# A change to a kernel

A Trainium2 kernel in raw Bass. Each change is traced through the code before it is run; then its result is given, and at the end why.

## The inputs

From the reference program:

~~~python
D_MODEL = 1024
BATCH = 1
SEQ = 512
DEPTH = 1
D_MIX = 2 * D_MODEL
SSD_INNER = D_MIX // 2
SSD_HEAD_DIM = 64
SSD_HEADS = SSD_INNER // SSD_HEAD_DIM
SSD_GROUPS = 2
SSD_HEADS_PER_GROUP = SSD_HEADS // SSD_GROUPS
SSD_STATE = 128
CONV_WIDTH = 4
CONV_DIM = SSD_INNER + 2 * SSD_GROUPS * SSD_STATE
CHUNK = 128
POOL_WINDOWS = (2, 4, 8, 16)
POOL_WIDTH = D_MIX - SSD_INNER
POOL_GROUP_DIM = POOL_WIDTH // len(POOL_WINDOWS)
IN_PROJ_DIM = SSD_INNER + CONV_DIM + SSD_HEADS + POOL_WIDTH
MEM_LEN = 256
XATTN_HEADS = 4
XATTN_HEAD_DIM = D_MODEL // XATTN_HEADS
D_FF = int(math.ceil((8 * D_MODEL / 3) / 256) * 256)
EPS = 1e-6
DEPTH_2 = 2
N_A_LAYERS = DEPTH_2 // 2
N_B_LAYERS = DEPTH_2 - N_A_LAYERS
HEAD_DIM = 64
SB_HEADS = D_MODEL // HEAD_DIM
NSA_HEADS = D_MODEL // HEAD_DIM
NSA_KV_GROUPS = 4
NSA_HPG = NSA_HEADS // NSA_KV_GROUPS
CMP_LEN = 32
CMP_STRIDE = 16
CMP_HIDDEN = 256
SEL_LEN = 64
SEL_TOPK = 16
WINDOW = 512
D_FF_2 = 4 * D_MODEL
ROPE_THETA = 500000.0
def setup_inputs(seed=0):
    out = dict(first_inputs(seed))
    for name, value in second_inputs(seed + 1).items():
        if name != "x":
            out[name + "_2"] = value
    return out
def setup_inputs(seed=0):
    import zlib
    import numpy as np
    out = dict(_drawn_inputs(seed))
    spreads = {}
    factors = {'conv_b': 2.851,
     'd_skip': 6.62,
     'ssd_norm': 4.462,
     'pool_scale': 4.826,
     'xattn_norm': 8.0,
     'mem_norm': 8.0,
     'ffn_norm': 4.197,
     'kv_norm_2': 8.0,
     'cmp_pos_2': 2.78,
     'nsa_gate_b_2': 7.194,
     'final_norm_2': 2.87}
    for name, (base, spread) in spreads.items():
        noise = np.random.default_rng([zlib.crc32(name.encode()), seed]).standard_normal(out[name].shape)
        drawn = base * np.exp(spread * noise) if base else spread * noise
        out[name] = __import__('jax').numpy.asarray(drawn.astype(out[name].dtype))
    for name, factor in factors.items():
        out[name] = (out[name] * factor).astype(out[name].dtype)
    return out
~~~

## The kernel

This version passes the check below. Parts that the changes do not touch are left out, as marked.

~~~python
import concourse.bass as bass
from concourse import mybir
import numpy as np
F = mybir.dt.float32
I32 = mybir.dt.int32
R = mybir.dt.float32r
BF = mybir.dt.bfloat16
ALU = mybir.AluOpType
ACT = mybir.ActivationFunctionType
AX = mybir.AxisListType
S, D, ML = 512, 1024, 256
NEG = -1.0e30
# ... lines 13 to 29 left out
def constants():
# ... lines 31 to 57 left out
    for base in (0, 64):
        for o, sign in ((0, -1), (8, 1)):
            rc[base + o:base + o + 8] = np.cos(ang)
            rs[base + o:base + o + 8] = sign * np.sin(ang)
# ... lines 62 to 123 left out
        self.preload_act_table_set = e.preload_act_table_set if e else self.skip
class Pool(Engine):
    def __init__(self, e=None):
        super().__init__(e)
        self.tensor_tensor = e.tensor_tensor if e else self.skip
        self.tensor_scalar = e.tensor_scalar if e else self.skip
class Sync(Engine):
    def __init__(self, e=None):
        super().__init__(e)
        self.dma_start = e.dma_start if e else self.skip
class Buf:
    def __init__(self, t, *freed):
        self.t, self.freed = t, list(freed)
class Ring:
    def __init__(self, bufs):
        self.bufs, self.i = bufs, 0
    def next(self):
        b = self.bufs[self.i % len(self.bufs)]
        self.i += 1
        return b
class Pair:
    def __init__(self, hi, lo):
        self.hi, self.lo = hi, lo
def program(nc, A, cols_d, const_d, out_d):
    NR, NH = 5, 4
    base = [(nc.sbuf_base + 63) // 64 * 64]
    limit = nc.sbuf_usable_end
    def size(shape, dt=F):
        n = 4 if dt != BF else 2
        for x in shape[1:]:
            n *= x
        return (n + 63) // 64 * 64
    def sb(name, shape, dt=F):
        t = nc.alloc_sbuf_tensor_at(name, shape, dt, offset=base[0])
        base[0] += size(shape, dt)
        assert base[0] <= limit, (name, base[0], limit)
        return t
    class Phase:
        def __init__(self, at, tag):
            self.at, self.tag = at, tag
        def sb(self, name, shape, dt=F):
            t = nc.alloc_sbuf_tensor_at(f"{self.tag}_{name}", shape, dt, offset=self.at)
            self.at += size(shape, dt)
            assert self.at <= limit, (name, self.at, limit)
            return t
    cols = sb("cols", [128, NCOLS])
    cst = sb("cst", [128, CONST["TRI"][0]])
    maskb = sb("maskb", [128, 4, 128], BF)
    Ib = sb("Ib", [128, 128], BF)
    small = sb("small", [128, 64])
# ... lines 174 to 179 stand in the diff
    X = Pair(sb("XH", [128, 8, S], R), sb("XL", [128, 8, S], R))
    RS0 = base[0]
    rs = sb("rs", [128, S])
    acc = Buf(sb("acc", [128, S]))
    sqr = Ring([Buf(sb(f"sq{i}", [128, S])) for i in range(2)])
    tmp = Ring([Buf(sb(f"tmp{i}", [128, S])) for i in range(4)])
    nrms = sb("nrms", [128, 80])
    sb_small = sb("sb_small", [128, 64])
    PH0 = base[0]
    XB = Pair(*(Phase(PH0 + 4 * 8 * S * i, f"xb{i}").sb("x", [128, 8, S], R) for i in range(2)))
    PS = [Buf(nc.alloc_psum_tensor(f"ps{i}", [128, 512], F)) for i in range(8)]
    psr = Ring(PS[0:7])
    NB = PS[7]
    lanes = pe_, v_, a_, g_, s_ = [Lane() for _ in range(5)]
    marks = []
    def mark(lane, name, by=1):
        marks.append(Mark(lane, nc.alloc_semaphore(name), by))
        return marks[-1]
    w_in = [mark(s_, f"weights_in_{i}", 16) for i in range(NR)]
    x_in = [mark(s_, f"x_in_{n}", 16) for n in range(4)]
    eye_in, cols_in = mark(a_, "eye_in", 16), mark(a_, "params_in", 16)
    cst_in, masks_in = mark(s_, "constants_in", 16), mark(s_, "masks_in", 16)
    mem_in, cmp_in, out_done = mark(s_, "mem_in", 16), mark(s_, "cmp_in", 16), mark(s_, "out_done", 16)
    swapped = [mark(s_, f"swapped_{i}", 16) for i in range(2)]
    w_hi, w_lo = mark(a_, "weights_hi"), mark(v_, "weights_lo")
    x_hi, x_lo = mark(a_, "x_hi"), mark(v_, "x_lo")
    h_new, v_made = mark(v_, "h_new"), mark(v_, "dve_made")
    a_made, g_made = mark(a_, "act_made"), mark(g_, "pool_made")
    act_squared = mark(a_, "act_squared")
    proj, turned = mark(pe_, "projected"), mark(pe_, "turned")
    summed, scored, mixed = mark(pe_, "summed"), mark(pe_, "scored"), mark(pe_, "mixed")
    def col(name, k, n=1, p=128):
        at, _ = COLS[name]
        return cols[0:p, at + k:at + k + n]
    def con(name, p0=0, p1=128, a=0, b=None):
        at, w = CONST[name]
        return cst[p0:p1, at + a:at + (w if b is None else b)]
    use = {}
    def plan(buf, ev, *freed):
        assert ev not in use, ev
        use[ev] = (buf.t, buf.freed)
        buf.freed = list(freed)
    def take(e, ev):
        t, freed = use[ev]
        for m, key in freed:
            e.wait_ge(*m.at(*key))
        return t
    def got(ev):
        return use[ev][0]
    def fence(e, stage):
# ... lines 230 to 252 left out
        before = pairs_of.get("last")
# ... lines 254 to 312 left out
            if g == 1 and not gated:
                jobs += pair(g, c) + pair(g, c + 2) + downs(0, 0, 8)
            else:
                jobs += pair(g, c) + downs(g - 1, 0, 4) + pair(g, c + 2) + downs(g - 1, 4, 8)
        return jobs + downs(last, 0, 8)
    def ffn_units(tag, gated, groups, up, gate, down):
        for kind, g, c in ffn_jobs(gated, groups):
            if kind in ("gate", "up"):
                w, at = gate if kind == "gate" else up
                unit(f"{tag}{kind[0]}{c}", wcols(w, at + 128 * c))
            elif kind in ("gates", "ups"):
                w, at = gate if kind == "gates" else up
                unit_pair(f"{tag}{kind[0]}p{c}", wcols(w, at + 128 * c), wcols(w, at + 128 * c + 128))
            else:
                n, c0 = groups[g], sum(groups[:g])
                if c % (8 // n) == 0:
                    unit(f"{tag}d{g}_{c // (8 // n)}", wcols(down, 128 * c, 1024 // n, 128 * c0, 128 * (c0 + n)))
    wgu = A["w_gate_up"][0]
    ffn_units("f", True, GU, (wgu, 2816), (wgu, 0), A["w_down"][0])
    sbq = A["sb_w_qkv_2"][0]
    for o in (0, 8):
        unit(f"sq{o}", wcols(sbq, 128 * o))
    for b in range(2):
        for kk in range(4):
            unit(f"sv{b}{kk}", wcols(sbq, 2048 + 512 * b, 512, 256 * kk, 256 * kk + 256))
    for c in range(1, 8):
        for o in (c, 8 + c):
            unit(f"sq{o}", wcols(sbq, 128 * o))
    for o in range(8):
        unit(f"so{o}", wcols(A["sb_w_o_2"][0], 128 * o))
    def mlp_units(tag, l):
        ffn_units(tag, False, [4] * 8, (A["mlp_w1_2"][l], 0), None, A["mlp_w2_2"][l])
    mlp_units("m", 0)
    nkv = A["nsa_w_kv_2"]
    for o in range(4):
        unit(f"nc{o}", wcols(nkv, 128 * o))
    for r in range(8):
        kind, o = r // 2 % 2, r % 2
        if r < 4:
            unit(f"nk{kind}{o}", wcols(nkv, 512 + 512 * kind + 128 * o))
        else:
            unit(f"nv{kind}{o}", wcols(nkv, 768 + 512 * kind, 256, 512 * o, 512 * o + 512))
        unit(f"c1{r // 4}{r % 4}", wcols(A["cmp_w1_2"][r // 4], 0, 256, 512 * (r % 4), 512 * (r % 4) + 512), plain=True)
    nq = A["nsa_w_q_2"][0]
    for o in range(8):
        if o == 4:
            unit("ng", wcols(nq, 1008, 64), plain=True)
            raw_done[RI["ng"]] = [(v_made, ("ngw",))]
        unit(f"nq{o}", wcols(nq, 128 * o))
# ... lines 362 to 368 stand in the diff
        return t[:, 0:k * n].rearrange("p (k n) -> p k n", k=k)
    def raw_tile(r):
        ap = RW[r]
        k, n = ap.shape[1:]
        return RAW[r % NR][:, 0:k * n].rearrange("p (k n) -> p k n", k=k)
    def wait_source(e, i):
        kind, r, _ = U[i]
        if kind == "sum":
            e.wait_ge(*g_made.at("wsum", *r))
        else:
            e.wait_ge(*w_in[r % NR].at(r))
    def source(i):
        kind, r, _ = U[i]
        if kind == "sum":
            return SU[r[1]][:, :, :]
        return raw_tile(r)[:, 1::2, :] if kind == "odd" else raw_tile(r)
    def sp_weight(e, r):
        if r >= NR:
            for m, key in raw_done[r - NR]:
                e.wait_ge(*m.at(*key))
        e.dma_start(raw_tile(r), RW[r]).then_inc(*w_in[r % NR].up(r))
    nexts = {}
    def act_weights(e, upto):
        for i in range(nexts["hi"], min(upto + 1, len(U))):
            nexts["hi"] = i + 1
            if i in plain_units:
                continue
            wait_source(e, i)
            if i >= NH:
                e.wait_ge(*proj.at("unit", i - NH))
            e.copy(shaped(WH[i % NH], i), source(i)).then_inc(*w_hi.up(i))
    def dve_weights(e, upto):
        for i in range(nexts["lo"], min(upto + 1, len(U))):
            nexts["lo"] = i + 1
            if i in plain_units:
                continue
            wait_source(e, i)
            e.wait_ge(*w_hi.at(i))
            e.tensor_tensor(shaped(WL[i % NH], i), source(i), shaped(WH[i % NH], i).bitcast(F),
                            ALU.subtract).then_inc(*w_lo.up(i))
    def pool_sums(e, name, turned):
        a, b, q0, before = pairs_of[name]
        ta, tb = raw_tile(a), raw_tile(b)
        e.wait_ge(*w_in[b % NR].at(b))
        if turned:
            e.wait_ge(*x_lo.at("t" + turned, 0))
        elif before:
            e.wait_ge(*w_lo.at(UI[before + ":12"]))
        e.tensor_tensor(SU[0][:, 0:4, :], tb[:, 0::2, :], tb[:, 1::2, :], ALU.add).then_inc(*g_made.up())
        e.wait_ge(*g_made.now())
        e.wait_ge(*w_in[a % NR].at(a))
        e.tensor_tensor(SU[0][:, 4:8, :], SU[0][:, 0:4, :], ta[:, 0::2, :], ALU.subtract).then_inc(
            *g_made.up("wsum", name, 0))
        if turned:
            e.wait_ge(*x_lo.at("t" + turned, 1))
        elif before:
            e.wait_ge(*w_lo.at(UI[before + ":43"]))
        e.tensor_tensor(SU[1][:, 4:8, :], ta[:, 0::2, :], tb[:, 0::2, :], ALU.subtract).then_inc(*g_made.up())
        e.wait_ge(*g_made.at("wsum", name, 0))
        e.tensor_tensor(SU[1][:, 0:4, :], ta[:, 1::2, :], SU[0][:, 4:8, :], ALU.subtract).then_inc(
            *g_made.up("wsum", name, 1))
    def mm(e, out, a, b, start, stop):
        return e.matmul(out, a, b, start=start, stop=stop, skip_group_check=True)
    def project(e, name, x, tag, out, key, nk=8, c=0, k0=0, n=S, m=128):
        i = UI[name]
        e.wait_ge(*w_lo.at(i))
        wh, wl = shaped(WH[i % NH], i), shaped(WL[i % NH], i)
        for k in range(nk):
            e.wait_ge(*x_lo.at(tag, k0 + k))
            xh, xl = x.hi[:, k0 + k, 0:n], x.lo[:, k0 + k, 0:n]
            mm(e, out, wh[:, k, c:c + m], xh, k == 0, False)
            mm(e, out, wh[:, k, c:c + m], xl, False, False)
            f = mm(e, out, wl[:, k, c:c + m], xh, False, k == nk - 1)
        f.then_inc(*proj.up(*key))
        if not proj.final:
            proj.name("unit", i)
    def act_hi(e, x, tag, k, src, scale=None, n=S):
        if scale is None:
            e.copy(x.hi[:, k, 0:n], src).then_inc(*x_hi.up(tag, k))
        else:
            e.activation(x.hi[:, k, 0:n], src, ACT.Copy, scale=scale).then_inc(*x_hi.up(tag, k))
    def dve_lo(e, x, tag, k, src, scale=None, n=S):
        hi, lo = x.hi[:, k, 0:n], x.lo[:, k, 0:n]
        e.wait_ge(*x_hi.at(tag, k))
        if scale is None:
            e.tensor_tensor(lo, src, hi.bitcast(F), ALU.subtract).then_inc(*x_lo.up(tag, k))
        else:
            e.scalar_tensor_tensor(lo, src, scale, hi.bitcast(F), ALU.mult, ALU.subtract).then_inc(*x_lo.up(tag, k))
    def turns(e, out, blocks):
        for o, p, src, ident in blocks:
            f = e.transpose(out[0:p, o:o + src.shape[0]], src, ident)
        return f
# ... lines 461 to 467 stand in the diff
    def std(n):
        return nrms[:, norm_at[n]:norm_at[n] + 4]
    def inv(n):
        return nrms[:, norm_at[n] + 4:norm_at[n] + 8]
    def plan_square(n, k):
        if k == 0:
            plan(acc, ("acc", n), (summed, (n,)))
        else:
            plan(sqr.next(), ("sq", n, k), (summed, (n,)) if lone(n, k) else (g_made, ("acc", n, k)))
    def plan_squares(n):
        for k in range(8):
            plan_square(n, k)
    def lone(n, k):
        return n == "end" and k == 7
    def plan_sum(n):
        plan(NB, ("sum", n), (a_made if n != "st" else v_made, ("root", n)))
    def plan_spread(n):
        plan(NB, ("spread", n), (a_made, ("rs", n)))
        tmp.next()
    def square_of(e, n, k):
        return take(e, ("sq", n, k) if k else ("acc", n))
    def act_square(e, n, k, src):
        e.activation(square_of(e, n, k)[:, :], src, ACT.Square).then_inc(*act_squared.up(n, k))
    def pool_add(e, n, k, squared):
        if k and not lone(n, k):
            a = got(("acc", n))
            e.wait_ge(*squared.at(n, 0))
            e.wait_ge(*squared.at(n, k))
            if k > 1:
                e.wait_ge(*g_made.at("acc", n, k - 1))
            e.tensor_tensor(a[:, :], a[:, :], got(("sq", n, k))[:, :], ALU.add).then_inc(*g_made.up("acc", n, k))
    def pe_sum(e, n):
        t, a = take(e, ("sum", n)), got(("acc", n))
        e.wait_ge(*g_made.at("acc", n, 6 if n == "end" else 7))
        if n == "st":
            e.wait_ge(*g_made.at("weighted", 7))
        if n == "end":
            e.wait_ge(*act_squared.at(n, 7))
        for i in range(4):
            at = slice(128 * i, 128 * i + 128)
            if n == "st":
                mm(e, t[:, 2 * i:2 * i + 1], a[:, at], con("ONES", b=1), True, True)
                f = mm(e, t[:, 2 * i + 1:2 * i + 2], acc2[:, at], con("ONES", b=1), True, True)
            else:
                f = mm(e, t[:, i:i + 1], a[:, at], con("ONES", b=1), True, n != "end")
                if n == "end":
                    f = mm(e, t[:, i:i + 1], got(("sq", n, 7))[:, at], con("ONES", b=1), False, True)
        f.then_inc(*summed.up(n))
    def act_root(e, n):
        e.wait_ge(*summed.at(n))
# ... lines 518 to 539 left out
    xt = Phase(PH0, "p0").sb("xt", [128, 4, D])
    xv = A["x"][0].rearrange("(i p) d -> p i d", p=128)
    p0 = Phase(PH0 + 49152, "p0")
    masks = p0.sb("masks", [128, 768])
    xscr = p0.sb("xscr", [128, D])
# ... lines 545 to 560 left out
    def act_start(e):
# ... lines 562 to 566 left out
        for k in range(8):
            e.wait_ge(*turned.at("x", k))
            act_hi(e, X, "mix", k, got(("x", k))[:, :], col("mix_norm", k))
# ... lines 570 to 590 left out
    def pe_start_piece(e, k):
# ... lines 592 to 596 left out
        mm(e, t[:, :], wh[:, k, :], X.hi[:, k, :], k == 0, False)
        mm(e, t[:, :], wh[:, k, :], X.lo[:, k, :], False, False)
        f = mm(e, t[:, :], wl[:, k, :], X.hi[:, k, :], False, k == 7)
# ... lines 600 to 619 left out
    def dve_start(e):
# ... lines 621 to 626 left out
        for k in range(8):
            dve_lo(e, X, "mix", k, got(("x", k))[:, :], col("mix_norm", k))
# ... lines 629 to 644 left out
    ph = Phase(PH0, "mx")
    r1 = ph.at
    dp = Pair(ph.sb("dh", [128, 8, S], R), ph.sb("dl", [128, 8, S], R))
    ph1 = Phase(r1, "my")
    xsf = ph1.sb("xsf", [128, 8, S])
    xc = ph1.sb("xc", [128, 4, D])
# ... lines 651 to 654 left out
    yp = Pair(ph.sb("yh", [128, 4, S], R), ph.sb("yl", [128, 4, S], R))
    prev = Phase(r2, "mz").sb("prev", [128, 3, D])
# ... lines 657 to 659 left out
    early = Phase(PH0 + 4 * 8 * S * 4, "mv")
# ... lines 661 to 667 left out
    more += [Phase(r2 + 4 * 3 * D + 4 * S * i, f"mz{i}").sb("more", [128, S]) for i in range(2)]
# ... lines 669 to 780 left out
    def pe_mix_job(e, n):
# ... lines 782 to 801 left out
        else:
            project(e, name, X, "mix", t[:, :], key)
# ... lines 804 to 875 left out
    def pe_mix_piece(e, n, k0, k1):
# ... lines 877 to 880 left out
        for k in range(k0, k1):
            mm(e, t[:, :], wh[:, k, :], X.hi[:, k, :], k == 0, False)
            mm(e, t[:, :], wh[:, k, :], X.lo[:, k, :], False, False)
            f = mm(e, t[:, :], wl[:, k, :], X.hi[:, k, :], False, k == 7)
# ... lines 885 to 1039 left out
    def act_y(e, j):
        e.wait_ge(*v_made.at("y", j))
        e.wait_ge(*proj.at("piece", NZ[7], j))
        act_hi(e, X, "y", j, xsf[:, j, :], col("ssd_norm", j))
# ... lines 1044 to 1198 left out
    def dve_y(e, j):
        e.wait_ge(*v_made.at("y", j))
        dve_lo(e, X, "y", j, xsf[:, j, :], col("ssd_norm", j))
# ... lines 1202 to 1328 left out
    mst = Phase(PH0 + 92672, "mm").sb("mst", [128, 8])
    mt = Phase(PH0 + 4 * 8 * S * 4 + 8192, "mm").sb("mt", [128, 2, D])
    phm = Phase(PH0 + 4 * 8 * S * 2, "mm")
    mp = Pair(phm.sb("mh", [128, 8, ML], R), phm.sb("ml", [128, 8, ML], R))
# ... lines 1333 to 1349 left out
    def pe_out_piece(e, o, k0, k1):
# ... lines 1351 to 1354 left out
        for k in range(k0, k1):
            e.wait_ge(*x_lo.at("y", k))
            mm(e, t[:, :], wh[:, k, :], X.hi[:, k, :], k == 0, False)
            mm(e, t[:, :], wh[:, k, :], X.lo[:, k, :], False, False)
            f = mm(e, t[:, :], wl[:, k, :], X.hi[:, k, :], False, k == 7)
# ... lines 1360 to 1363 left out
    def pe_mix_out(e):
        pe_out_piece(e, 0, 0, 6)
        pe_out_piece(e, 1, 0, 2)
        for o in range(8):
            if o < 2:
                pe_out_piece(e, o, 6 - 4 * o, 8)
            else:
                t = take(e, ("ms", o))
                project(e, f"os{o}", X, "y", t[:, :], ("ms", o))
# ... lines 1373 to 1452 left out
    ph = Phase(PH0 + 2 * 4 * 8 * S + 2 * 4 * 8 * ML, "xa")
    KT = Pair(ph.sb("kh", [128, 8, ML], R), ph.sb("kl", [128, 8, ML], R))
    VT = Pair(ph.sb("vh", [128, 2, D], R), ph.sb("vl", [128, 2, D], R))
    php = Phase(PH0 + 2 * 4 * 8 * S, "xp")
    pts = Ring([Buf(Pair(php.sb(f"h{i}", [128, 2, S], R), php.sb(f"l{i}", [128, 2, S], R))) for i in range(2)])
# ... lines 1458 to 1555 left out
    def pe_xattn_out(e, o, k0, k1):
# ... lines 1557 to 1560 left out
        for k in range(k0, k1):
            e.wait_ge(*x_lo.at("xo", k))
            mm(e, t[:, :], wh[:, k, :], X.hi[:, k, :], k == 0, False)
            mm(e, t[:, :], wh[:, k, :], X.lo[:, k, :], False, False)
            f = mm(e, t[:, :], wl[:, k, :], X.hi[:, k, :], False, k == 7)
# ... lines 1566 to 1569 left out
    def pe_xattn_scores(e, n):
# ... lines 1571 to 1573 left out
        for kk in range(2):
            o = 2 * h + kk
            qh, ql = X.hi[:, o, 128 * i:128 * i + 128], X.lo[:, o, 128 * i:128 * i + 128]
# ... lines 1577 to 1596 left out
    def pe_xattn(e):
# ... lines 1598 to 1624 left out
        for o in range(3, 8):
            t = take(e, ("xoo", o))
            project(e, f"xo{o}", X, "xo", t[:, :], ("xoo", o))
        pe_.end("xa")
    def act_xattn_q(e, o):
        e.wait_ge(*v_made.at("xq", o))
        act_hi(e, X, "xq", o, got(("xqs", o))[:, :])
    def act_xattn(e):
# ... lines 1633 to 1653 left out
        for n in range(-1, 21):
# ... lines 1655 to 1672 left out
            if n >= 8 and n % 4 == 0:
                h = (n - 8) // 4
                for m in range(2):
                    e.wait_ge(*mixed.at("xv", h, m))
                    act_hi(e, X, "xo", 2 * h + m, got(("xo", h, m))[:, :])
# ... lines 1678 to 1695 left out
    def dve_xattn_ql(e, o):
        e.wait_ge(*v_made.at("xq", o))
        dve_lo(e, X, "xq", o, got(("xqs", o))[:, :])
    def dve_xattn(e):
# ... lines 1700 to 1721 left out
        for n in range(-1, 21):
            u, half = xq_of(n)
            left = 1 + (n + 1) // 2 if n % 2 and 1 <= n <= 11 else None
            if 0 <= n < 16:
                t, w = got(("xs", n)), take(e, ("xm", n))
                e.wait_ge(*scored.at("xs", n))
                e.reduce_max(w[:, 0:1], t[:, 0:ML], AX.X).then_inc(*v_made.up())
                e.wait_ge(*v_made.now())
                e.tensor_scalar(w[:, 1:2], w[:, 0:1], -1.0 / 16, None, ALU.mult).then_inc(*v_made.up("xm", n))
            if u is not None and half == 0:
                dve_weights(e, UI[f"xq{u}"] + 2)
            if n in XO_LOW_AT:
                dve_weights(e, UI[f"xo{XO_LOW_AT[n]}"])
            if left is not None:
                dve_xattn_ql(e, left)
            if 1 <= n < 17:
                b = n - 1
                w, pt = got(("xm", b)), got(("xp", b))
                e.wait_ge(*a_made.at("xe", b))
                e.reciprocal(w[:, 3:4], w[:, 2:3]).then_inc(*v_made.up())
                e.wait_ge(*v_made.now())
                e.tensor_scalar(pt[:, 0:ML], pt[:, 0:ML], w[:, 3:4], None, ALU.mult).then_inc(*v_made.up("xp", b))
            if half and u is not None:
                dve_xattn_q(e, u)
            if 2 <= n < 18:
                b = n - 2
                P_ = got(("xpts", b // 4))
                hi, lo = (x[:, :, 128 * (b % 4):128 * (b % 4) + 128] for x in (P_.hi, P_.lo))
                e.wait_ge(*x_hi.at("xpt", b))
                e.tensor_tensor(lo, got(("xt", b))[:, 0:256].rearrange("p (j t) -> p j t", j=2), hi.bitcast(F),
                                ALU.subtract).then_inc(*x_lo.up("xpt", b))
            if n >= 8 and n % 4 == 0:
                h = (n - 8) // 4
                for m in range(2):
                    dve_lo(e, X, "xo", 2 * h + m, got(("xo", h, m))[:, :])
        def out(o):
            e.wait_ge(*proj.at("xoo", o))
            e.wait_ge(*act_squared.at("xa", o))
            add_h(e, "xa", "ms", o, got(("xoo", o))[:, :])
        def low(o):
            e.wait_ge(*h_new.at("xa", o))
            dve_lo(e, XB, "ff", o, H[:, o, :], col("ffn_norm", o))
        for o in range(8):
            dve_weights(e, UI[f"xo{o}"] + 2)
            if o >= 1:
                out(o - 1)
            if o >= 2:
                low(o - 2)
        out(7)
        low(6)
        low(7)
        v_.end("xa")
    def pool_xattn(e):
        for o in range(8):
            pool_add(e, "ff", o, act_squared)
            if o in (2, 4):
                pool_combine(e, "ff", o // 2 - 1)
# ... lines 1779 to 1785 stand in the diff
    tiles = Ring([Buf(pht.sb(f"up{i}", [128, S])) for i in range(4)])
    turned_at = [t[:, :, :].rearrange("p (a k) n -> p a (k n)", k=2) for t in SU]
    turned_at += [Q4[:, :, :], tb[:, 0:2, :].rearrange("p a (b t) -> p (a b) t", b=2)]
    def act_turned_in(e, tag, k, gain):
        j = k // 2
        if k % 2 == 0 and j >= 2:
            e.wait_ge(*g_made.at("turned", tag, j - 2))
        e.activation(tb[:, k % 4, :], H[:, k, :], ACT.Copy, scale=gain).then_inc(*a_made.up("tb", tag, k))
    def pool_combine(e, tag, j):
        e.wait_ge(*a_made.at("tb", tag, 2 * j))
        e.wait_ge(*a_made.at("tb", tag, 2 * j + 1))
        b1, b2 = ([tb[:, i, 0:256], tb[:, i, 256:512]] for i in (j % 2 * 2, j % 2 * 2 + 1))
        t = [turned_at[j][:, i, :] for i in range(4)]
        e.tensor_tensor(t[0], b1[1], b1[0], ALU.subtract).then_inc(*g_made.up())
        e.wait_ge(*g_made.now())
        e.tensor_tensor(t[1], b2[1], t[0], ALU.subtract).then_inc(*g_made.up())
        n = g_made.now()
        e.tensor_tensor(t[2], b2[1], b1[1], ALU.subtract).then_inc(*g_made.up())
        e.wait_ge(*n)
        e.tensor_tensor(t[3], b2[0], t[1], ALU.subtract).then_inc(*g_made.up("turned", tag, j))
    def act_combined(e, tag, j):
        e.wait_ge(*g_made.at("turned", tag, j))
        e.copy(TT.hi[:, j, :, :], turned_at[j]).then_inc(*x_hi.up("t" + tag, j))
    def dve_combined(e, tag, j):
        e.wait_ge(*x_hi.at("t" + tag, j))
        e.tensor_tensor(TT.lo[:, j, :, :], turned_at[j], TT.hi[:, j, :, :].bitcast(F), ALU.subtract).then_inc(
            *x_lo.up("t" + tag, j))
    class Ffn:
        def __init__(self, tag, groups, norm, x, at, was, readers):
            self.tag, self.groups, self.norm, self.was, self.readers = tag, groups, norm, was, readers
            self.x = x
            ph = Phase(at, f"f{tag}")
            self.hid = [Pair(ph.sb(f"h{i}", [128, 4, S], R), ph.sb(f"l{i}", [128, 4, S], R)) for i in range(2)]
            self.jobs, self.units = ffn_jobs(tag == "f", groups), []
            for kind, g, c in self.jobs:
                if kind == "down":
                    self.units.append(f"{tag}d{g}_{c // (8 // groups[g])}")
                else:
                    self.units.append(f"{tag}{kind[0]}p{c}" if kind[-1] == "s" else f"{tag}{kind[0]}{c}")
            self.last = len(groups) - 1
            self.last_up = max(n for n, j in enumerate(self.jobs) if j[0] in ("up", "ups"))
            self.last_down = {j[1]: n for n, j in enumerate(self.jobs) if j[0] == "down"}
            self.steps = {n: [] for n in range(len(self.jobs) + 5)}
            for n, (kind, g, c) in enumerate(self.jobs):
                if kind[-1] == "s":
                    quick = kind == "gates" or self.jobs[n + 1][0] != "down" and self.jobs[n + 2][0] != "down" or g == 0
                    for step, lag in zip(("sum_b", "scale_a", "scale_b", "act_a", "act_b", "low_a", "low_b"),
                                         (1, 1, 1, 1, 1, 2, 2) if quick else (1, 1, 2, 2, 3, 3, 4)):
                        self.steps[n + lag].append((step, n))
# ... lines 1835 to 1883 left out
        def pe_pair(self, e, n):
# ... lines 1885 to 1891 left out
            def combined(i):
                def of(j):
                    e.wait_ge(*x_lo.at(t, j))
                    return TT.hi[:, j, i, :], TT.lo[:, j, i, :]
# ... lines 1896 to 1979 left out
        def act(self, e, before, after, late=None):
# ... lines 1981 to 2065 left out
        def dve(self, e, before, after, late=None):
# ... lines 2067 to 2108 left out
    def act_before_stick(e, k):
# ... lines 2110 to 2113 left out
        t = take(e, ("gx", k)) if k else acc2
        e.activation(t[:, :], H[:, k, :], ACT.Square, scale=col("first", k)).then_inc(*a_made.up("gx", k))
    def pool_weighted(e, k):
        e.wait_ge(*a_made.at("gx", k))
        if k:
            if k > 1:
                e.wait_ge(*g_made.at("weighted", k - 1))
            e.tensor_tensor(acc2[:, :], acc2[:, :], got(("gx", k))[:, :], ALU.add).then_inc(
# ... lines 2122 to 2124 left out
    def act_both(e, k):
# ... lines 2126 to 2128 left out
        act_square(e, "ns", k, H[:, k, :])
    def dve_both(e, k):
        dve_lo(e, XB, "kv", k, H[:, k, :], col("kv_norm", k))
    ph = Phase(XAT, "st")
    q_s = ph.sb("q", [128, 8, S])
    k_s = ph.sb("k", [128, 8, S])
    XO = Pair(*(Phase(XAT + 4 * 8 * S * i, f"so{i}").sb("x", [128, 8, S], R) for i in range(2)))
    ph = Phase(PH0 + 32768, "st")
    v_s = ph.sb("v", [128, 4, D])
    rs1 = Phase(PH0 + 96256, "st").sb("rs1", [128, S])
# ... lines 2139 to 2143 left out
    Lh = [Ring([Buf(ph.sb(f"Lh{j}", [128, 2, wl_[j]], R))]) for j in range(3)]
    Ll = [Ring([Buf(ph.sb(f"Ll{j}", [128, 2, wl_[j]], R))]) for j in range(3)]
    phr = Phase(RS0 + 2 * 4 * S, "sr")
    after = [(mixed, ("spread", "one"))]
# ... lines 2148 to 2480 left out
            if 0 <= n < NST:
                dve_stick_terms(e, n)
            if 1 <= n < NST + 1 and ST[n - 1][1] in (1, 2):
                dve_stick_sum(e, n - 1)
            if n >= 5 and n % 3 == 2:
                c = n // 3 - 1
                dve_lo(e, XO, "so", c, got(("so", c))[:, :])
            if n == NST:
                dve_weights(e, UI["so2"])
        v_.end("heads_st")
        fence(e, "heads_st")
        def add(o):
            e.wait_ge(*proj.at("soo", o))
            e.wait_ge(*g_made.at("fe", o))
            e.tensor_tensor(H[:, o, :], H[:, o, :], got(("soo", o))[:, :], ALU.add).then_inc(*h_new.up("st", o))
        def low(o):
            e.wait_ge(*h_new.at("st", o))
            dve_lo(e, XB, "m", o, H[:, o, :], col("ng", 8 + o))
        for o in range(8):
            dve_weights(e, UI[f"so{o}"] + 2)
            if o >= 1:
                add(o - 1)
            if o >= 2:
                low(o - 2)
        add(7)
        low(6)
        low(7)
        v_.end("st")
    def pool_stick(e):
        for n in range(NST):
            L, hi = got(("L", n)), take(e, ("Lh", n))
            for part in parts(n):
                e.wait_ge(*v_made.at("sp", n, heads_of(part)[-1]))
                e.tensor_scalar(blocks(hi, n, part), blocks(L, n, part), 1.0, 0.0, ALU.mult, ALU.add).then_inc(
                    *g_made.up("hi", n, part.start))
            if ST[n][1] in (1, 2):
                pool_stick_sum(e, n)
            if 4 <= n < 12:
                k = n - 4
                e.wait_ge(*a_made.at("first", k))
                e.wait_ge(*a_made.at("rs", "one"))
                e.tensor_tensor(H[:, k, :], H[:, k, :], rs1[:, :], ALU.mult).then_inc(*g_made.up("fe", k))
        g_.end("heads_st")
        fence(e, "heads_st")
        for o in range(8):
            pool_add(e, "m", o, act_squared)
            if o in (2, 4):
                pool_combine(e, "m", o // 2 - 1)
        g_.end("st")
        pool_combine(e, "m", 2)
# ... lines 2531 to 2537 stand in the diff
    kd = [Pair(pkh.sb(f"{w}h", [128, 4, S], R), pkl.sb(f"{w}l", [128, 4, S], R)) for w in ("ks", "kw")]
    ph = Phase(pkl.at, "ns")
    vs = [ph.sb("vs", [128, 4, 256]), ph.sb("vw", [128, 4, 256])]
    gat = ph.sb("gat", [128, 4, 48])
    kc = ph.sb("kc", [128, 4, 31])
    vc = ph.sb("vc", [128, 4, 64])
    cmpw = ph.sb("cmpw", [128, 4, 64])
    gsel = ph.sb("gsel", [128, 48])
    cp0 = [Buf(ph.sb(f"cp{m}", [128, S])) for m in range(2)]
    r3 = ph.at
    rope = ph.sb("rope", [128, 2, S])
    w2 = ph.sb("w2", [128, 2, 2, 2, 64])
    hdn = ph.sb("hdn", [128, 2, 2, 4, 32])
    cm = Ring([Buf(ph.sb(f"cw{i}", [128, 124])) for i in range(6)])
    RCt, RSt = rope[:, 0, :], rope[:, 1, :]
    phx = Phase(XAT, "nt")
    pt4 = [phx.sb(f"pts{n}", [128, 13, 128]) for n in range(4)]
    npts = [Ring([Buf(pt4[2 * i + m], (proj, ("nq", 7))) for i in range(2)]) for m in range(2)]
    cp1 = [Buf(phx.sb(f"cp{m}", [128, S]), (proj, ("nq", 7))) for m in range(2)]
    late = Buf(phx.sb("late", [128, S]), (proj, ("nq", 7)))
    ptc = Phase(RS0, "nc").sb("ptc", [128, 4, S])
    phe = Phase(r3 + 4 * 2 * S, "ne")
    over = [Buf(phe.sb(f"t{i}", [128, S]), (mixed, ("vc",))) for i in range(4)]
    beyond = [Buf(phe.sb(f"e{i}", [128, S])) for i in range(2)]
    swaps = [phe.sb(f"swap{i}", [128, S]) for i in range(2)]
    swap = Ring([Buf(t, (v_made, ("swap_zero",))) for t in swaps])
    tmp10 = Ring(beyond + over + [tmp.bufs[i] for i in (0, 3, 1, 2)])
    five5 = Ring(PS[0:5])
    scr, ptr = Ring(PS[0:4]), Ring(PS[4:6])
    PARTS = [((3, 0),), ((2, 0),), ((0, 0), (1, 128))]
    NS = [(c, part, kind) for c in range(8) for kind in range(2) for part in PARTS]
    NN = len(NS)
    CM = [(cc, m) for cc in range(2) for m in range(2)]
    NK = [(kind, o) for kind in range(2) for o in range(2)]
    NQ = [0, 1, 2, 3, 8, 4, 5, 6]
    TURN_AT = {2: 0, 17: 1}
    TURNED_AT = {3: 0, 17: 1}
    MAX_AT = {4: 0, 7: 1}
    GATE_AT = {9: (1, 0), 11: (1, 1)}
    VALUES = {0: (0,), 1: (1,), 2: (2, 3)}
    def query_unit(o):
        return "ng" if o == 8 else f"nq{o}"
    def kv_unit(r):
        return "nk%d%d" % NK[r] if r < 4 else "nv%d%d" % NK[r - 4]
    def c1_done(n):
        return proj if n % 4 == 3 else mixed
    def plan_rotate(key):
        plan(swap.next(), ("rb", *key), (g_made, ("rot", *key)))
        if key[0] == "q" and key[1] < 7:
            plan(tmp.next(), ("ra", *key), (x_lo, ("qr", key[1])))
# ... lines 2588 to 2592 left out
    def plan_nsa():
        for n in range(4):
            plan(five5.next(), ("nkv", n), (v_made, ("nc", n)))
            if n == 1:
                plan_spread("ns")
# ... lines 2598 to 2613 left out
        for t, o in enumerate(NQ):
            plan({5: PS[2], 6: PS[3]}[o] if o in (5, 6) else five5.next(), ("nq", o), (v_made, ("nq", o)))
            if o == 3:
                plan(sqr.next(), ("ngw",), (proj, ("nq", 8)))
# ... lines 2618 to 2629 left out
        plan(PS[4], ("nq", 7), (v_made, ("nq", 7)))
# ... lines 2631 to 2653 left out
        for o in range(8):
            plan(psr.next(), ("noo", o), (h_new, ("ns", o)))
# ... lines 2656 to 2665 left out
    def rotate_src(key):
        if key[0] == "q":
            return got(("q", key[1]))[:, :], ("nq", key[1])
# ... lines 2669 to 2725 left out
    def pe_cmp_scores(e, c):
# ... lines 2727 to 2729 left out
        e.wait_ge(*v_made.at("nq", c))
# ... lines 2731 to 2817 left out
    def pe_last_query(e, half):
        i = UI["nq7"]
        t = got(("nq", 7)) if half else take(e, ("nq", 7))
        e.wait_ge(*w_lo.at(i))
        wh, wl = shaped(WH[i % NH], i), shaped(WL[i % NH], i)
        for k in range(4 * half, 4 * half + 4):
            mm(e, t[:, :], wh[:, k, :], X.hi[:, k, :], k == 0, False)
            mm(e, t[:, :], wh[:, k, :], X.lo[:, k, :], False, False)
            f = mm(e, t[:, :], wl[:, k, :], X.hi[:, k, :], False, k == 7)
        if half:
            f.then_inc(*proj.up("nq", 7))
# ... lines 2829 to 2859 left out
    def pe_gates(e):
        i, t, w = UI["ng"], take(e, ("nq", 8)), gate_weights()
# ... lines 2862 to 2865 left out
        f.then_inc(*proj.up("nq", 8))
# ... lines 2867 to 2876 left out
    def pe_gates_turn(e):
        t, src = take(e, ("ngT",)), got(("ng",))
        e.wait_ge(*v_made.at("nq", 8))
# ... lines 2880 to 2882 left out
    def pe_nsa(e):
        for n in range(4):
            t = take(e, ("nkv", n))
            project(e, f"nc{n}", XB, "kv", t[:, :], ("nkv", n))
            if n == 0:
                pe_sum(e, "ns")
            if n == 1:
                pe_spread(e, "ns")
# ... lines 2891 to 2897 left out
        for t, o in enumerate(NQ):
            if o == 8:
                pe_gates(e)
            else:
                project(e, f"nq{o}", X, "nq", take(e, ("nq", o))[:, :], ("nq", o))
# ... lines 2903 to 2930 left out
        pe_.end("ns")
# ... lines 2932 to 2962 left out
    def act_nsa(e):
        fence(e, "m")
        def queries_in(k):
            act_hi(e, X, "nq", k, H[:, k, :], col("ng", 16 + k))
        for n in range(4):
            act_weights(e, UI[f"nc{n}"] + 2)
            if n == 1:
                act_root(e, "ns")
                act_rs(e, "ns", [(v_made, ("m", fm.last_up))])
            queries_in(n)
        done = 0
        for r in range(8):
# ... lines 2975 to 2984 left out
            if r == 5:
                act_tokens(e, "nv0", lambda t: vs[0][:, t, :], 256, 4, inv("ns"))
        act_tokens(e, "nv1", lambda t: vs[1][:, t, :], 256, 4, inv("ns"))
# ... lines 2988 to 3025 left out
        for o in range(8):
            act_weights(e, UI[f"no{o}"] + 2)
            if o >= 1:
                e.wait_ge(*h_new.at("ns", o - 1))
                act_hi(e, X, "n", o - 1, H[:, o - 1, :], col("ng", 24 + o - 1))
                act_square(e, "n", o - 1, H[:, o - 1, :])
                act_turned_in(e, "n", o - 1, col("ng", 24 + o - 1))
        e.wait_ge(*h_new.at("ns", 7))
        act_hi(e, X, "n", 7, H[:, 7, :], col("ng", 31))
        act_square(e, "n", 7, H[:, 7, :])
        act_turned_in(e, "n", 7, col("ng", 31))
        a_.end("ns")
    def dve_cmp_max(e, cc, m):
        t, p, w = by_head(got(("cz", cc, m))), by_head(take(e, ("cp", cc, m))), cmpw[:, 2 * cc + m, :]
        e.wait_ge(*scored.at("cz", cc, m))
        e.tensor_reduce(w[:, 0:16], t, AX.X, ALU.max).then_inc(*v_made.up("cm", cc, m))
# ... lines 3042 to 3050 left out
    def dve_cmp_gate(e, cc, m):
        p, w = by_head(got(("cp", cc, m))), cmpw[:, 2 * cc + m, :]
        e.wait_ge(*a_made.at("ce", cc, m))
        e.tensor_reduce(w[:, 16:32], p, AX.X, ALU.add).then_inc(*v_made.up())
# ... lines 3055 to 3064 left out
    def dve_nsa_scores(e, n):
        w = take(e, ("nm", n))
        for m in range(2):
            e.wait_ge(*scored.at("nz", n, m))
            for o, (i, a) in enumerate(NS[n][1]):
                r = 2 * o + m
                f = e.tensor_reduce(w[:, r:r + 1], got(("nz", n, m))[:, a:a + 128 * (i + 1)], AX.X, ALU.max, negate=True)
# ... lines 3072 to 3097 left out
    def dve_nsa(e):
        fence(e, "m")
        def queries_in(k):
            dve_lo(e, X, "nq", k, H[:, k, :], col("ng", 16 + k))
        def leave(n):
            bank = got(("nkv", n))
            e.wait_ge(*proj.at("nkv", n))
            if n < 4:
                c, g0 = n // 2, 2 * (n % 2)
                e.wait_ge(*a_made.at("rs", "ns"))
# ... lines 3108 to 3113 left out
            else:
                t = take(e, ("nk", *NK[n - 4]))
                scaled(e, "ns", t[:, :], bank).then_inc(*v_made.up("nk", *NK[n - 4]))
        def query(o):
            t = take(e, ("q", o))
            e.wait_ge(*proj.at("nq", o))
            scaled(e, "ns", t[:, :], got(("nq", o))).then_inc(*v_made.up("nq", o))
        for n in range(4):
            dve_weights(e, UI[f"nc{n}"] + 2)
            if n == 1:
                dve_inv(e, "ns")
# ... lines 3125 to 3141 left out
        def gates_in():
            t = take(e, ("ng",))
            e.wait_ge(*proj.at("nq", 8))
            e.wait_ge(*a_made.at("rs", "ns"))
            scaled(e, "ns", t[:, :], got(("nq", 8))).then_inc(*v_made.up("nq", 8))
# ... lines 3147 to 3191 left out
        for n in range(NN + 7):
            if n == 2:
                query(7)
                e.wait_ge(*v_made.at("nq", 7))
# ... lines 3196 to 3218 left out
            if n in GATE_AT:
                dve_cmp_gate(e, *GATE_AT[n])
            if n > 3 and n in TURNED_AT:
                dve_cmp_turned(e, TURNED_AT[n])
            if n >= 12 and n % 6 == 0:
                out(n // 6 - 2)
        v_.end("heads_ns")
        fence(e, "heads_ns")
        def add(o):
            e.wait_ge(*proj.at("noo", o))
            e.wait_ge(*act_squared.at("ns", o))
            e.wait_ge(*x_lo.at("nq", o))
            e.wait_ge(*x_lo.at("kv", o))
            add_h(e, "ns", "m7", o, got(("noo", o))[:, :])
        def low(o):
            e.wait_ge(*h_new.at("ns", o))
            dve_lo(e, X, "n", o, H[:, o, :], col("ng", 24 + o))
        for o in range(8):
            dve_weights(e, UI[f"no{o}"] + 2)
            if o >= 1:
                add(o - 1)
            if o >= 2:
                low(o - 2)
        add(7)
        low(6)
        low(7)
        v_.end("ns")
    def pool_nsa(e):
        fence(e, "m")
        for kind, o in NK:
            pool_rotate(e, ("k", kind, o))
        for o in range(6):
            pool_rotate(e, ("q", o))
            if o == 4:
                for m in range(2):
                    pool_cmp(e, 0, m)
        pool_rotate(e, ("q", 6))
        for n in range(NN):
            pool_nsa_scale(e, n)
            if n == 21:
                pool_rotate(e, ("q", 7))
            if n in GATE_AT:
                pool_cmp(e, *GATE_AT[n])
        g_.end("heads_ns")
        fence(e, "heads_ns")
        for o in range(8):
            pool_add(e, "n", o, act_squared)
            if o in (2, 4):
                pool_combine(e, "n", o // 2 - 1)
        g_.end("ns")
# ... lines 3269 to 3275 stand in the diff
        e.activation(hg[:, k, :], H[:, k, :], ACT.Copy, scale=col("final", k)).then_inc(*a_made.up("hg", k))
        act_square(e, "end", k, H[:, k, :])
    def dve_last(e, k):
        pass
    def pe_late(e, k):
        t = take(e, ("ht", k))
        e.wait_ge(*a_made.at("hg", k))
        turns(e, t, [(128 * i, 128, hg[:, k, 128 * i:128 * i + 128], con("I")) for i in range(4)]).then_inc(
            *turned.up("h", k))
    def act_late(e, k):
        if k % 2 == 0:
            e.wait_ge(*turned.at("h", k))
            e.copy(ot[:, :, 128 * k:128 * k + 128], got(("ht", k))[:, :].rearrange("p (i c) -> p i c", i=4)).then_inc(
                *a_made.up("ht", k))
    def dve_late(e, k):
        if k % 2:
            e.wait_ge(*turned.at("h", k))
            e.tensor_copy(ot[:, :, 128 * k:128 * k + 128],
                          got(("ht", k))[:, :].rearrange("p (i c) -> p i c", i=4)).then_inc(*v_made.up("ht", k))
    def act_final(e):
        act_root(e, "end")
        e.wait_ge(*v_made.at("inv", "end"))
        e.wait_ge(*v_made.at("ht", 7))
        e.wait_ge(*a_made.at("ht", 6))
        for i in range(4):
            e.activation(ot[:, i, 0:512], ot[:, i, 0:512], ACT.Copy, scale=inv("end")[:, i:i + 1]).then_inc(
                *a_made.up("out", i))
    def dve_final(e):
        dve_inv(e, "end")
        e.wait_ge(*v_made.at("inv", "end"))
        e.wait_ge(*v_made.at("ht", 7))
        e.wait_ge(*a_made.at("ht", 6))
        for i in range(4):
            e.tensor_scalar(ot[:, i, 512:1024], ot[:, i, 512:1024], inv("end")[:, i:i + 1], None, ALU.mult).then_inc(
                *v_made.up("out", i))
    def sp_final(e):
        for i in range(4):
            e.wait_ge(*a_made.at("out", i))
            e.wait_ge(*v_made.at("out", i))
            e.dma_start(out_d[0, 128 * i:128 * i + 128, :], ot[:, i, :]).then_inc(*out_done.up(i))
        e.wait_ge(*out_done.at(3))
    plan_start()
    plan_mix()
    plan_xattn()
    ff.plan(None)
    plan_weighted()
    plan_next("st")
    plan_stick()
    fm.plan(None)
    plan_next("ns")
    plan_nsa()
    fn.plan(plan_late)
    plan_next("end")
    def tensor_program(e):
# ... lines 3330 to 3336 left out
        fn.pe(e, pe_late)
        pe_sum(e, "end")
    def vector_program(e):
# ... lines 3340 to 3347 left out
        fn.dve(e, "ns", dve_last, dve_late)
        dve_final(e)
    def scalar_program(e):
# ... lines 3351 to 3358 left out
        fn.act(e, "ns", act_last, act_late)
        act_final(e)
    def pool_program(e):
# ... lines 3362 to 3365 left out
        fm.pool(e, "ns")
        pool_nsa(e)
        fn.pool(e, "end")
# ... lines 3369 to 3434 left out
def kernel(**inputs):
# ... lines 3436 to 3442 left out
    out = nc.dram_tensor("out_0", (1, S, D), F, kind="ExternalOutput").ap()
# ... lines 3444 to 3446 left out
~~~

## The check

Each version is built for the chip and then run in the instruction-level simulator with its race detector on. The run must end, and the outputs must be finite and agree with the reference within bounds. A version can fail by a data race, a semaphore race, a deadlock, NaN or inf, wrong values, a read of memory that it has not written, or a refusal by the build. The simulator fills memory that was never written with NaN and refuses most reads of bytes that still belong to an earlier tile.

## Change 1, to the kernel above

~~~diff
--- before.py
+++ after.py
@@ -174,6 +174,7 @@
     trir = sb("trir", [128, 2, 128], R)
     H = sb("H", [128, 8, S])
     RAW = [sb(f"raw{i}", [128, 1024]) for i in range(NR)]
+    base[0] += 64
     WH = [sb(f"wh{i}", [128, 1024], R) for i in range(NH)]
     WL = [sb(f"wl{i}", [128, 1024], R) for i in range(NH)]
     XAT = base[0]
@@ -362,7 +363,7 @@
     for o in range(8):
         unit(f"no{o}", wcols(A["nsa_w_o_2"][0], 128 * o))
     mlp_units("n", 1)
-    SU0 = PH0 + 65536
+    SU0 = PH0 + 65664
     SU = [Phase(SU0 + 4096 * i, "su").sb(f"s{i}", [128, 8, 128]) for i in range(2)]
     def shaped(t, i):
         k, n = U[i][2]
@@ -461,7 +462,7 @@
     EPS = {1e-6: small[:, 0:1], 1e-5: small[:, 1:2]}
     ONE1 = small[:, 2:3]
     g12 = small[:, 8:16]
-    acc2 = Phase(PH0 + 90112, "n2").sb("acc2", [128, S])
+    acc2 = Phase(PH0 + 90240, "n2").sb("acc2", [128, S])
     norm_eps = {"n1": 1e-6, "y": 1e-6, "xa": 1e-6, "ff": 1e-6, "one": 1e-6, "st": 1e-5, "m": 1e-5, "ns": 1e-5,
                 "n": 1e-5, "end": 1e-5}
     norm_at = {n: 8 * i for i, n in enumerate(norm_eps)}
@@ -1779,7 +1780,7 @@
         g_.end("xa")
         pool_combine(e, "ff", 2)
         pool_combine(e, "ff", 3)
-    TT = Pair(*(Phase(PH0 + 32768 + 16384 * i, f"tt{i}").sb("t", [128, 4, 4, 256], R) for i in range(2)))
+    TT = Pair(*(Phase(PH0 + 32896 + 16384 * i, f"tt{i}").sb("t", [128, 4, 4, 256], R) for i in range(2)))
     pht = Phase(SU0 + 8192, "tp")
     Q4 = pht.sb("q", [128, 4, 256])
     tb = pht.sb("tb", [128, 4, S])
@@ -2531,7 +2532,7 @@
         pool_combine(e, "m", 3)
     ff = Ffn("f", GU, "ff", XB, XAT, "xa", [(v_made, ("xq", 7))])
     fm = Ffn("m", [4] * 8, "m", XB, XAT, "st", [(g_made, ("fe", 7))])
-    fn = Ffn("n", [4] * 8, "n", X, PH0, "ns", [(v_made, ("nq", 7))])
+    fn = Ffn("n", [4] * 8, "n", X, PH0 + 64, "ns", [(v_made, ("nq", 7))])
     ph = Phase(PH0 + 8 * S * 8, "ns")
     X2 = ph.sb("x2", [128, 2, 4, 512])
     pkh, pkl = Phase(PH0 + 8 * S * 8, "nk"), Phase(ph.at, "nk")
@@ -3269,7 +3270,7 @@
         pool_combine(e, "n", 2)
         pool_combine(e, "n", 3)
     hg = Phase(PH0 + 4 * 8 * S * 4, "fi").sb("hg", [128, 8, S])
-    ot = Phase(PH0 + 32768, "fi").sb("ot", [128, 4, D])
+    ot = Phase(PH0 + 32896, "fi").sb("ot", [128, 4, D])
     def plan_late(k):
         plan(psr.next(), ("ht", k), ((a_made, v_made)[k % 2], ("ht", k)))
     def act_last(e, k):
~~~

### Trace

1. The diff, hunk by hunk.
 - `base[0] += 64` after `RAW`: WH, WL, XAT, X, RS0, rs, acc, sq, tmp, nrms, sb_small and PH0 rise 64 bytes.
 - `SU0` goes from PH0+65536 to PH0+65664.
 - `acc2` goes from PH0+90112 to PH0+90240.
 - `TT` goes from PH0+32768 to PH0+32896.
 - `fn` hidden tiles go from PH0 to PH0+64.
 - `ot` goes from PH0+32768 to PH0+32896.
 - No semaphore, bank, shape or loop changes.

2. First hunk. `XAT = base[0]` and `RS0 = base[0]` are read after the addition, and XB uses PH0, so aliases written against XAT, RS0 or PH0 move together. The pad is a multiple of the 64-byte rounding in `size`, so fp32 and fp32r starts stay aligned.

3. New byte map, relative to PH0. XB is 0..32768. TT.hi is 4\*4\*256\*4 = 16384 bytes, 32896..49280; TT.lo is 49280..65664. SU[0] is 65664..69760, SU[1] ..73856, Q4 ..77952, tb ..86144, the four `up` tiles ..94336. These meet exactly; nothing used together in an FFN overlaps.

4. Does acc2 still fit its alias? `up2` starts at 86144+4096 = 90240, exactly acc2's new start, ending 92288. The old pair matched at 90112. `mst` at 92672..92704 stays clear.

5. `fn.hid`: four tensors of 8192 bytes from 64, ending 32832. TT.hi starts at 32896, so 64 bytes stay free. `fn` takes X as its input, not XB. The tail 32768..32832 newly lies over X2 and kd[0].hi (X2 begins at 8\*S\*8 = 32768). Could a hidden write meet a score read of ks? Hidden tiles need an FFN up product, which PE issues after the `noo` projections and all scores; the Trainium skill (TensorE) says matmuls start and complete in program order. Closed by that chain.

6. `ot` is 32896..49280, equal to TT.hi and beyond hid's end 32832. It is written in `act_late`/`dve_late` after `turned ("h", k)`, hence after the last up pair read TT.hi on PE.

7. `hg` stays at 65536..81920. Its first 128 bytes now lie on the end of TT.lo (j=3, i=3, last 32 floats), a new alias. Trip k=0: `act_last` writes hg[0] from final H[0], which requires the last group's down projection; PE reads TT.lo only in pairs, before it. Middle trip k=4 (73728..75776) touches SU[1] and Q4; k=7 (79872..81920) touches tb. The last weight sums were converted before PE's last pair through `w_lo`. No new unordered access.

8. Cross-attention: KT is 49152..65536, VT 65536..81920, pts 32768..49152. TT.hi now covers KT's first 128 bytes and TT.lo covers VT.hi's first 128. TT writes follow `g_made ("turned", ...)`, which follows tb, written after H's residual from `proj ("xoo", o)`. PE finished KT and VT before those projections ended.

9. Stick phase: v_s is 32768..49152, rs1 is 96256..98304, both outside the tiles' new end 94336. Is acc2's new tail 92160..92288 under a stick buffer? Lines 2139 to 2143 are left out. acc2's reader is `pe_sum(e, "st")`, an early PE item; buffers filled from later PE scores follow it. A DMA-filled or memset buffer there cannot be excluded from the print.

10. NSA: kd lows are 49152..65536, vs starts at 65536, r3 is 65536+8192+768+512+1024+1024+192+4096 = 81344. rope ends 85440, swaps are 97728..101824. The tails TT.hi 49152..49280 and TT.lo 65536..65664 reach kd.lo and vs[0]; `act_nsa`, `dve_nsa` and `pool_nsa` open with `fence(e, "m")`, and these buffers are filled from later projections. On the way out TT and SU are rewritten after `heads_ns` and `noo`. swaps, possibly zeroed early, stay above 94336. Loads of rope and w2 overlapped tb and tiles before as well; their waits are not printed.

11. Space. Named tensors below PH0, without cols and cst: 2560+16384+20480+32768+32768+2048+2048+4096+8192+320+256 = 121920, now 121984. Adding 101824 gives 223808, plus cols and cst. NCOLS, the constants and the limit's value are not printed; only 64 bytes are added, so the total cannot be closed.

12. Weighing. The map shifts consistently: TT, SU, acc2/up2, ot and hid keep their relations. The riskiest new access is hg[0] over TT.lo's tail, closed by `take`/`proj` order through the last down projection. What remains is 64 bytes of space and the hidden neighbours. The forecast is that the version passes.

Verdict before the run: it passes the check (chance of passing: 84 in 100).

### Result

The version passed the check. It also gave the right result on a Trainium2 chip.

## Why change 1 passed

A near version read memory that it had not written, or went out of bounds:

~~~text
RuntimeError: Attempt to read data for sbuf tensor fn_l1_171 (id: 128) accessed memory that's potentially conflicting with
  - fi_ot_212 (line 165, 
~~~

From that version to this one:

~~~diff
--- before.py
+++ after.py
@@ -3271,5 +3271,5 @@
         pool_combine(e, "n", 3)
     hg = Phase(PH0 + 4 * 8 * S * 4, "fi").sb("hg", [128, 8, S])
-    ot = Phase(PH0 + 32768, "fi").sb("ot", [128, 4, D])
+    ot = Phase(PH0 + 32896, "fi").sb("ot", [128, 4, D])
     def plan_late(k):
         plan(psr.next(), ("ht", k), ((a_made, v_made)[k % 2], ("ht", k)))
~~~

The easiest break is the boundary between the hidden tiles and `ot`. `Phase(at, f"f{tag}")` lays out h0, l0, h1 and l1 at 8192 bytes each. With `PH0 + 64`, `l1` occupies 24640..32832 from PH0. The near version kept `ot` at `PH0 + 32768`, so `ot` shared 32768..32832 with `l1`: the last 16 floats of its fourth chunk, and `ot[:, 0, 0:16]`. The message names `fn_l1` and `fi_ot`, and only the `ot` line differs.

The rule comes from the message: the simulator refuses most reads, under the old name, of bytes that another tensor's write has taken. `act_late` for k = 0 writes `ot[:, :, 0:128]` after `turned.at("h", 0)`. That point likely falls while later down projections of the last group still read `l1`. The truncated message does not name the instructions, and the `Ffn` bodies are left out.

Here `Phase(PH0 + 32896, "fi")` starts 64 bytes above `l1`'s end, so no wait on the down projections is needed. `ot` now coincides with TT.hi, 32896..49280. Its last read is likely the final pair, before those downs. The run found no conflict there.

The trace in hindsight. The forecast was right. Step 6 decided it: `ot` is "beyond hid's end 32832", recounted as 64 + 4 x 8192. Step 9 is false where it puts v_s and rs1 "both outside the tiles' new end 94336": v_s, 32768..49152, lies below that end and shares 32896..49152 with TT.hi; only rs1 lies above. Step 12 ranks hg[0] over TT.lo as riskiest; the near run faulted at `l1` against `ot`. Steps 9, 10 and 11 left doubts on unprinted buffers, waits and the space limit; the pass settles them for the build and simulator, and the chip gave the right result. Steps 5 to 8 rest partly on left-out `Ffn` bodies and fences. The other byte sums recount correctly.

To carry over. When a region of hand-placed tiles moves, compute the end of its last tile and check every separately written offset that used to begin exactly there, especially an output buffer filled while that last tile is still being read.
